# A change to a kernel

A Trainium2 kernel in Tile for eight cores. Each change is traced through the code before it is run; then its result is given, and at the end why.

## The inputs

From the reference program:

~~~python
D_MODEL = 1024
BATCH = 1
SEQ = 512
DEPTH = 2
DEC_BATCH = 1
DEC_SEQ = 512
PAST_LEN = 128
GRID_W = 64
HEAD_DIM = 64
EPS = 1e-6
ATTN_HEADS = 8
ATTN_KV_HEADS = 2
Q_BLOCK = 128
ROPE_THETA = 10000.0
GLA_HEADS = 4
GLA_RANK = 16
GLA_TAU = 16.0
GLA_CHUNK = 64
MLSTM_HEADS = 4
MLSTM_CHUNK = 64
ATTN_W = ATTN_HEADS * HEAD_DIM
KV_W = ATTN_KV_HEADS * HEAD_DIM
GLA_W = GLA_HEADS * HEAD_DIM
MLSTM_W = MLSTM_HEADS * HEAD_DIM
MIX_W = ATTN_W + GLA_W + MLSTM_W
D_FF = 2816
CONV_WIDTH = 3
IN_SPLITS = (ATTN_W, KV_W, KV_W,
             GLA_W, GLA_W, GLA_W, GLA_W, 2 * GLA_RANK,
             MLSTM_W, MLSTM_W, MLSTM_W, MLSTM_W, 4 * MLSTM_HEADS)
IN_DIM = sum(IN_SPLITS)
kernel_name = "hybrid_bidir_encoder_heads"
_drawn_inputs = setup_float32
def setup_float32(seed: int = 0) -> dict:
    key = jax.random.key(0)
    ks = jax.random.split(key, 20)
    f32 = jnp.float32
    nrm = lambda k, shape, scale: scale * jax.random.normal(k, shape, f32)
    gain = lambda k, shape: 1.0 + 0.02 * jax.random.normal(k, shape, f32)
    f_bias = jnp.linspace(3.0, 6.0, MLSTM_HEADS, dtype=f32)
    mlstm_gate_b = jnp.concatenate([nrm(ks[9], (DEPTH, 2, MLSTM_HEADS), 0.1),
                                    f_bias + nrm(ks[10], (DEPTH, 2, MLSTM_HEADS), 0.1)], axis=1)
    return {
        'x_prompt': jax.random.normal(ks[0], (BATCH, SEQ, D_MODEL), f32),
        'x_sample': jax.random.normal(ks[1], (DEC_BATCH, DEC_SEQ, D_MODEL), f32),
        'norm_mix_g': gain(ks[2], (DEPTH, D_MODEL)),
        'w_in': nrm(ks[3], (DEPTH, D_MODEL, IN_DIM), D_MODEL ** -0.5),
        'attn_qn_g': gain(ks[4], (DEPTH, HEAD_DIM)),
        'attn_kn_g': gain(ks[5], (DEPTH, HEAD_DIM)),
        'gla_gate_w2': nrm(ks[6], (DEPTH, 2, GLA_RANK, GLA_W), GLA_RANK ** -0.5),
        'gla_gate_b': nrm(ks[7], (DEPTH, 2, GLA_W), 0.1),
        'gla_norm_g': gain(ks[8], (DEPTH, HEAD_DIM)),
        'mlstm_gate_b': mlstm_gate_b,
        'mlstm_norm_g': gain(ks[11], (DEPTH, HEAD_DIM)),
        'w_out': nrm(ks[12], (DEPTH, MIX_W, D_MODEL), MIX_W ** -0.5),
        'norm_ffn_g': gain(ks[13], (DEPTH, D_MODEL)),
        'w_up': nrm(ks[14], (DEPTH, D_MODEL, 2 * D_FF), D_MODEL ** -0.5),
        'conv_w': nrm(ks[15], (DEPTH, CONV_WIDTH, 2 * D_FF), CONV_WIDTH ** -0.5),
        'conv_b': nrm(ks[16], (DEPTH, 2 * D_FF), 0.02),
        'w_down': nrm(ks[17], (DEPTH, D_FF, D_MODEL), D_FF ** -0.5),
    }
def setup_float32(seed=0):
    import zlib
    import numpy as np
    out = dict(_drawn_inputs(seed))
    spreads = {}
    factors = {'attn_qn_g': 8.0,
     'attn_kn_g': 8.0,
     'gla_gate_b': 2.803,
     'gla_norm_g': 5.219,
     'mlstm_norm_g': 3.19,
     'norm_ffn_g': 2.768,
     'conv_b': 2.809}
    for name, (base, spread) in spreads.items():
        noise = np.random.default_rng([zlib.crc32(name.encode()), seed]).standard_normal(out[name].shape)
        drawn = base * np.exp(spread * noise) if base else spread * noise
        out[name] = jnp.asarray(drawn.astype(out[name].dtype))
    for name, factor in factors.items():
        out[name] = (out[name] * factor).astype(out[name].dtype)
    return out
def setup_inputs():
    return {k: jnp.asarray(v).astype(jnp.bfloat16) for k, v in setup_float32(0).items()}
~~~

## The kernel

This version passes the check below.

~~~python
import math
import numpy as np
import concourse.bass as bass
from concourse import mybir
from concourse.libnrt import PhysicalAddress, get_dma_mask_from_physical, logical_to_physical_core_id
BF = mybir.dt.bfloat16
F32 = mybir.dt.float32
F16 = mybir.dt.float16
ACT = mybir.ActivationFunctionType
OP = mybir.AluOpType
AX = mybir.AxisListType
ET = mybir.EngineType
EPS = 1e-6
NARM = 512
ds = bass.ds
def input_shard_spec():
    return {}
def _tables():
    r = np.arange(512)
    row, col = (r // 64).astype(np.float32), (r % 64).astype(np.float32)
    inv = np.power(np.float32(10000.0), -np.arange(16, dtype=np.float32) / np.float32(16)).astype(np.float32)
    ang = np.stack([row[:, None] * inv, col[:, None] * inv], axis=1)
    c, s = np.cos(ang), np.sin(ang)
    cc = np.stack([c, c], axis=2).reshape(512, 64)
    ss = np.stack([-s, s], axis=2).reshape(512, 64)
    tok = lambda a: a.reshape(4, 128, 64).transpose(1, 0, 2).reshape(128, 256)
    i = np.arange(128)
    ident = np.eye(128)
    trif = (i[:, None] <= i[None, :]).astype(np.float32)
    trib = (i[:, None] >= i[None, :]).astype(np.float32)
    lo, hi = (i <= 63).astype(np.float32)[:, None], (i > 63).astype(np.float32)[:, None]
    blo, bhi = (i < 63).astype(np.float32)[:, None], (i >= 63).astype(np.float32)[:, None]
    b16 = np.concatenate([ident, trif, trib, np.ones((128, 128)), trif - lo, trib - bhi, hi, lo, blo, bhi, ident[::-1]], axis=1).astype(np.float16)
    return b16, np.concatenate([tok(cc), tok(ss)], axis=1).astype(np.float32)
def _mates(arm, dists):
    rank = arm.logical % 8
    base = arm.logical - rank
    out = []
    for d in dists:
        lg = base + (rank ^ d)
        ph = logical_to_physical_core_id(lg, arm.node_id_4, trn_type="TRN2")
        out.append((rank ^ d, PhysicalAddress.from_phys(ph), get_dma_mask_from_physical(arm.pa.phys, ph)))
    return rank, out
def _engines(mates, n):
    taken, res = 0, []
    for _, _, m in mates:
        free = [e for e in range(16) if (m & ~taken) >> e & 1][:n]
        assert len(free) == n
        mask = sum(1 << e for e in free)
        taken |= mask
        res.append(mask)
    return res
def kernel(tc, ins, outs):
    nc = tc.nc
    V, S, P, G = nc.vector, nc.scalar, nc.tensor, nc.gpsimd
    pools = [
        tc.tile_pool(name="const", bufs=1),
        tc.tile_pool(name="wts", bufs=1),
        tc.tile_pool(name="wk", bufs=1),
        tc.tile_pool(name="ps", bufs=1, space=bass.MemoryType.PSUM),
    ]
    cp, wp, wk, pp = [p.__enter__() for p in pools]
    def mm(shape=(128, 512), dt=F32):
        return pp.tile(list(shape), dt, name="mm", tag="mm", bufs=5)
    def acc(shape=(128, 512), dt=F32):
        return pp.tile(list(shape), dt, name="acc", tag="acc", bufs=3)
    def after(a, b):
        tc.add_manual_dep(a.ins, b.ins.name, mybir.DependencyInfo(mybir.DependencyClass.Sync, mybir.DependencyReason.DATA), reason="order")
    def gate(dmas, b):
        for i in dmas:
            after(i, b)
    def table(name, *prev):
        i = S.preload_act_table_set(name)
        for p in prev:
            after(i, p)
        return i
    LNEXP, SILU = "natural_log_exp_and_others", "silu_and_others"
    table(LNEXP)
    jS = nc.sync.snap(nc.sync.partition_id() % 4)
    jV = nc.vector.snap(nc.vector.partition_id() % 4)
    jG = nc.gpsimd.snap(nc.gpsimd.partition_id() % 4)
    t16, trope = _tables()
    c16d = nc.inline_tensor(t16, name="tab16")
    roped = nc.inline_tensor(trope, name="tabrope")
    NC16 = t16.shape[1]
    xf = wp.tile([128, 4, 1024], BF, name="xf", tag="WD")
    for arm in tc.SwitchCoreId([ET.Activation], n=128):
        src = ins["x_prompt" if arm.logical % 8 < 4 else "x_sample"][0]
        for T in range(4):
            S.dma_start(out=xf[:, T, :], in_=src[T * 128 : T * 128 + 128, :])
    c16 = cp.tile([128, NC16], F16, name="c16")
    grow = cp.tile([32, 128], BF, name="grow")
    nc.sync.dma_start(out=grow[0:16, :], in_=ins["norm_mix_g"][:, :].rearrange("l (k p) -> (l k) p", p=128))
    nc.sync.dma_start(out=grow[16:32, :], in_=ins["norm_ffn_g"][:, :].rearrange("l (k p) -> (l k) p", p=128))
    nc.sync.dma_start(out=c16[:], in_=c16d[:, :])
    W = [dict(), dict()]
    q = nc.sync
    def load_in(l, gate=None):
        d = W[l]
        win = ins["w_in"][l].rearrange("(k p) c -> p k c", p=128)
        d["F"] = wp.tile([128, 8, 256], BF, name="WF", tag="WF")
        d["T"] = wp.tile([128, 8, 512], BF, name="WT", tag="WT")
        d["G"] = wp.tile([128, 8, 16], BF, name="WG", tag="WG")
        d["3"] = wp.tile([128, 8, 36], BF, name="WF3", tag="WF3")
        out = []
        out.append(q.dma_start(out=d["3"][:, :, 0:32], in_=win[:, :, 1792:1824]))
        out.append(q.dma_start(out=d["G"][:], in_=win[:, :, 2848:2864]))
        out.append(q.dma_start(out=d["T"][:, :, 0:128], in_=win[:, :, ds(jS * 128, 128)]))
        for i, e in enumerate((512 + (jS // 2) * 64, 640 + (jS // 2) * 64)):
            out.append(q.dma_start(out=d["T"][:, :, 128 + i * 64 : 192 + i * 64], in_=win[:, :, ds(e, 64)]))
        for i, o in enumerate((1280, 1536, 2592, 2336)):
            out.append(q.dma_start(out=d["T"][:, :, 256 + i * 64 : 320 + i * 64], in_=win[:, :, ds(jS * 64 + o, 64)]))
        if l == 0:
            small()
        for i, o in ((2, 768), (3, 1024), (0, 1824), (1, 2080)):
            out.append(q.dma_start(out=d["F"][:, :, i * 64 : i * 64 + 64], in_=win[:, :, ds(jS * 64 + o, 64)]))
        return out
    def fix_in(l):
        d = W[l]
        gv = d["G"][:].rearrange("p k (g h) -> p k g h", h=4)
        V.tensor_copy(d["3"][:, :, 32:36].unsqueeze(3), gv[:, :, :, ds(jV, 1)])
    def load_mid(l):
        d = W[l]
        d["O"] = wp.tile([128, 8, 1024], BF, name="WO", tag="WO")
        wo = ins["w_out"][l]
        return [
            q.dma_start(out=d["O"][:, 0:8:2, :], in_=wo[0:512, :].rearrange("(s p) c -> p s c", p=128)),
            q.dma_start(out=d["O"][0:64, 1:8:2, :], in_=wo[512:768, :].rearrange("(s p) c -> p s c", p=64)),
            q.dma_start(out=d["O"][64:128, 1:8:2, :], in_=wo[768:1024, :].rearrange("(s p) c -> p s c", p=64)),
        ]
    def load_up(l):
        d = W[l]
        d["U"] = wp.tile([128, 8, 1408], BF, name="WU", tag="WU", bufs=1)
        wu = ins["w_up"][l].rearrange("(k p) c -> p k c", p=128)
        return [
            q.dma_start(out=d["U"][:, :, 0:640], in_=wu[:, :, ds(jS * 704, 640)]),
            q.dma_start(out=d["U"][:, :, 640:1280], in_=wu[:, :, ds(jS * 704 + 2816, 640)]),
            q.dma_start(out=d["U"][:, :, 1280:1344], in_=wu[:, :, ds(jS * 704 + 640, 64)]),
            q.dma_start(out=d["U"][:, :, 1344:1408], in_=wu[:, :, ds(jS * 704 + 640 + 2816, 64)]),
        ]
    def load_dn(l, part):
        d = W[l]
        wd = ins["w_down"][l]
        if part == 0:
            d["D"] = wp.tile([128, 4, 6, 1024], BF, name="WD", tag="WD", bufs=1)
        out = []
        for r in (0, 1) if part == 0 else (2, 3):
            out.append(q.dma_start(out=d["D"][:, r, 0:5, :], in_=wd[r * 704 : r * 704 + 640, :].rearrange("(c p) n -> p c n", p=128)))
        if part == 1:
            out.append(q.dma_start(out=d["D"][0:64, :, 5, :], in_=wd.rearrange("(r f) n -> f r n", r=4)[640:704, :, :]))
        return out
    w2 = [cp.tile([96, 128], BF, name=f"w2{l}") for l in range(2)]
    rope = wk.tile([128, 512], F32, name="rope", tag="EB")
    gbb = cp.tile([128, 2, 4, 4], BF, name="gbb")
    nrm = cp.tile([128, 4, 2, 64], BF, name="nrm")
    def load_w2(l):
        for n in range(2):
            q.dma_start(out=w2[l][16 * n : 16 * n + 16, n * 64 : n * 64 + 64], in_=ins["gla_gate_w2"][l, n, :, ds(jS * 64, 64)])
            q.dma_start(out=w2[l][64:65, n * 64 : n * 64 + 64], in_=ins["gla_gate_b"][l, n : n + 1, ds(jS * 64, 64)])
    def small():
        load_w2(0)
        mgb = ins["mlstm_gate_b"]
        q.dma_start(
            out=gbb[:].rearrange("p l g h -> p (l g h)"),
            in_=(mgb[:, :, :].rearrange("l g h -> (l g h)") if len(mgb.shape) == 3 else mgb[:, :].rearrange("l g -> (l g)")).partition_broadcast(128),
        )
        for i, k in enumerate(("attn_qn_g", "attn_kn_g", "gla_norm_g", "mlstm_norm_g")):
            q.dma_start(out=nrm[:, i].rearrange("p l d -> p (l d)"), in_=ins[k][:, :].rearrange("l d -> (l d)").partition_broadcast(128))
        q.dma_start(out=rope[:], in_=roped[:, :])
    for l in range(2):
        G.memset(w2[l][:], 0.0)
    load_in(0)
    load_w2(1)
    load_mid(0)
    cpr = cp.tile([16, 704], BF, name="cpr")
    q.dma_start(out=cpr[0:12, :], in_=ins["conv_w"][:, :, :].rearrange("l w (s f) -> (l w s) f", s=2)[:, ds(jS * 704, 704)])
    q.dma_start(out=cpr[12:16, :], in_=ins["conv_b"][:, :].rearrange("l (s f) -> (l s) f", s=2)[:, ds(jS * 704, 704)])
    load_up(0)
    ident, trif, trib, ones16, RF, RB = (c16[:, i * 128 : i * 128 + 128] for i in range(6))
    uF, uB = c16[:, 768:770], c16[:, 770:772]
    cosT = rope[:, 0:256].rearrange("p (t d) -> p t d", t=4)
    sinT = rope[:, 256:512].rearrange("p (t d) -> p t d", t=4)
    rev16 = c16[:, 772:900]
    eps = cp.tile([128, 1], F32, name="eps")
    V.memset(eps[:], EPS)
    ln8 = cp.tile([128, 1], F32, name="ln8")
    V.memset(ln8[:], -math.log(8.0))
    one = cp.tile([128, 1], F32, name="one")
    V.memset(one[:], 1.0)
    zero = cp.tile([128, 1], F32, name="zero")
    V.memset(zero[:], 0.0)
    identb = cp.tile([128, 128], BF, name="identb")
    V.tensor_copy(identb[:], ident)
    sel = cp.tile([128, 2], BF, name="sel")
    V.memset(sel[:], 0.0)
    nsel = [cp.tile([128, 128], BF, name=f"nsel{dr}") for dr in range(2)]
    for dr in range(2):
        V.memset(sel[dr * 32 : dr * 32 + 1, dr : dr + 1], 1.0)
        V.memset(nsel[dr][:], 0.0)
        V.memset(nsel[dr][dr * 32 : dr * 32 + 1, :], -1.0)
    cap = []
    for dr, tri in enumerate((trif, trib)):
        c_ = cp.tile([128, 128], BF, name=f"cap{dr}")
        V.tensor_scalar(c_[:], tri, 1.0, 1e30, OP.subtract, OP.mult)
        cap.append(c_)
    gp_ = mm((128, 1024), BF)
    P.transpose(gp_[:, 0:32], grow[0:32, :], identb[0:32, 0:32])
    gcol = cp.tile([128, 32], F32, name="gcol")
    V.tensor_copy(gcol[:], gp_[:, 0:32])
    x = wk.tile([128, 1024], F32, name="x")
    HT = wk.tile([128, 4, 8, 128], F16, name="HT")
    AR = wk.tile([128, 4, 6, 128], F16, name="AR")
    MR = AR[:, :, 0:2, :]
    NCH = tuple((c, 256) for c in range(0, 1024, 256))
    OUT = [wk.tile([128, 8, w], BF, name=f"gath{i}") for i, (_, w) in enumerate(NCH)]
    MRow = wk.tile([128, 512], BF, name="MRow")
    MNat = wk.tile([128, 512], BF, name="MNat")
    acp = wk.tile([128, 2, 4, 33], BF, name="acp")
    G.memset(acp[:], 0.0)
    G.memset(MRow[:], 0.0)
    G.memset(MNat[:], 0.0)
    ba16 = wk.tile([96, 512], F16, name="ba16")
    G.memset(ba16[:], 0.0)
    G.memset(ba16[64:65, :], 1.0)
    TK = wk.tile([128, 4, 322], F16, name="TK")
    G.memset(TK[:, :, 0:1], 1.0)
    G.memset(TK[:, :, 321:322], 1.0)
    Tb = wk.tile([128, 4, 64], BF, name="Tb")
    G.memset(Tb[:], 0.0)
    NS = 28
    cc_cm = tc.collective(
        replica_groups=[list(range(8))],
        shared_outs=[HT[:], AR[:], *[o[:] for o in OUT]],
        sems=NS,
    )
    cc = cc_cm.__enter__()
    sems = list(cc.sems)
    def exchange(*pieces):
        mine = [sems.pop(0) for _ in pieces]
        for arm in tc.SwitchCoreId([ET.Pool], n=NARM):
            rank, mates = _mates(arm, range(4))
            masks = _engines(mates, 4)
            for (src, dst, _), sem in zip(pieces, mine):
                cc.remote_dma_fused(
                    [
                        bass.RemoteDMATransfer(
                            dma_engine_mask=m,
                            srcs=[src(lg & 3)],
                            dsts=[bass.Dst(dst(rank & 3), rid=pa.rid, pnc=pa.pnc, write_sem=sem.sem)],
                        )
                        for (lg, pa, _), m in zip(mates, masks)
                    ]
                )
        for (_, _, acq), sem in zip(pieces, mine):
            cc.wait_inc(sem, 16, acquire=[acq])
    last = []
    def scaled(src, rstd, on_act):
        xs = wk.tile([128, 1024], F16, name="xs", tag="xs", bufs=2)
        V.tensor_scalar(xs[:, 0:512], src[:, 0:512], rstd, None, OP.mult)
        if on_act:
            S.activation(xs[:, 512:1024], src[:, 512:1024], ACT.Copy, scale=rstd)
        else:
            V.tensor_scalar(xs[:, 512:1024], src[:, 512:1024], rstd, None, OP.mult)
        return xs
    def turned(xs):
        tps = []
        for h in range(2):
            tp = mm((128, 1024), F16)
            for k in range(4):
                kk = h * 4 + k
                P.transpose(tp[:, k * 128 : k * 128 + 128], xs[:, kk * 128 : kk * 128 + 128], ident)
            tps.append(tp[:, 0:512].rearrange("p (k t) -> p k t", k=4))
        return tps
    def gained(tps, gi, put, ndve):
        for j in range(4):
            k0 = j * 2
            o, v = put(k0, k0 + 2), tps[j // 2][:, (j % 2) * 2 : (j % 2) * 2 + 2, :]
            if j < ndve:
                V.tensor_tensor(o, v, gcol[:, gi * 8 + k0 : gi * 8 + k0 + 2].unsqueeze(2).to_broadcast([128, 2, 128]), OP.mult)
            else:
                for k in range(2):
                    last[:] = [S.activation(o[:, k, :], v[:, k, :], ACT.Copy, scale=gcol[:, gi * 8 + k0 + k : gi * 8 + k0 + k + 1])]
    def normed(src, rstd, gi, put):
        xs = scaled(src, rstd, True)
        gained(turned(xs), gi, put, 3)
        return xs
    man0 = tc.manual_schedule(engines={ET.PE, ET.Activation, ET.DVE})
    man0.__enter__()
    sss = []
    for T in range(4):
        ss = wk.tile([128, 4], F32, name="ss", bufs=4)
        junk = wk.tile([128, 1024], BF, name="junk", tag=("E0", "E1")[T % 2])
        S.activation(junk[:], xf[:, T, :], ACT.Square, accum_out=ss[:, 0:1])
        S.activation(ss[:, 1:2], ss[:, 0:1], ACT.Ln, scale=1.0 / 1024, bias=eps[:])
        S.activation(ss[:, 2:3], ss[:, 1:2], ACT.Exp, scale=-0.5)
        sss.append(ss)
    w = acc()
    prev = None
    for T in range(5):
        if T < 4:
            xs = scaled(xf[:, T, :], sss[T][:, 2:3], False)
            tps = turned(xs)
            for i in range((2, 2, 2, 2)[T]):
                P.matmul(w[:], lhsT=ident, rhs=xs[:, 512:1024], start=True, stop=True)
        if prev is not None:
            gained(prev, 0, lambda a, b: HT[:, T - 1, a:b, :], (4, 3, 2, 2)[T - 1])
        prev = tps
    man0.__exit__(None, None, None)
    fix_in(0)
    def res_norm_gather(gi, yo, first=None):
        ss = wk.tile([128, 4], F32, name="ss", bufs=4)
        junk = wk.tile([128, 1024], BF, name="junk", tag="E0")
        V.tensor_tensor(x[:, 0:512], x[:, 0:512], yo[0][:], OP.add)
        S.activation(junk[:, 0:512], x[:, 0:512], ACT.Square, accum_out=ss[:, 0:1])
        for h in range(2):
            hs = slice(512 + h * 256, 768 + h * 256)
            V.tensor_tensor(x[:, hs], x[:, hs], yo[1][:, h * 256 : h * 256 + 256], OP.add)
            S.activation(junk[:, hs], x[:, hs], ACT.Square, accum_out=ss[:, 1 + h : 2 + h])
            if h == 0:
                V.tensor_tensor(ss[:, 0:1], ss[:, 0:1], ss[:, 1:2], OP.add)
                V.tensor_scalar(ss[:, 0:1], ss[:, 0:1], 1.0 / 1024, EPS, OP.mult, OP.add)
        S.activation(ss[:, 2:3], ss[:, 2:3], ACT.Ln, scale=1.0 / 1024, bias=ss[:, 0:1])
        S.activation(ss[:, 3:4], ss[:, 2:3], ACT.Exp, scale=-0.5)
        hT = wk.tile([128, 8, 128], F16, name="hT", tag="EB")
        def put(a, b):
            return hT[:, a:b, :]
        xs = normed(x[:], ss[:, 3:4], gi, put)
        w = mm()
        for i in range(7):
            P.matmul(w[:], lhsT=ident, rhs=xs[:, 512:1024], start=True, stop=True)
        if gi >= 2:
            table(SILU, last[0])
        exchange(*[(lambda lg, k=k: put(k, k + 2), lambda r, k=k: HT[:, r, k : k + 2, :], HT[:, :, k : k + 2, :]) for k in range(0, 8, 2)])
    gbh = cp.tile([128, 2, 4], F32, name="gbh")
    V.tensor_copy(gbh[:].unsqueeze(3), gbb[:, :, :, ds(jV, 1)])
    ropeA, ropeB = [], []
    for l in range(2):
        R = V if l == 0 else G
        g3 = wk.tile([128, 3, 64], F32, name=f"g3{l}", tag=("qa", "qb")[l])
        R.tensor_scalar(g3[:, 0, :], nrm[:, 0, l, :], 0.125, None, OP.mult)
        R.tensor_scalar(g3[:, 1, :], nrm[:, 0, l, :], 0.125, None, OP.mult)
        R.tensor_copy(g3[:, 2, :], nrm[:, 1, l, :])
        A = cp.tile([128, 4, 3, 64], F16, name=f"ropeA{l}")
        B = cp.tile([128, 4, 3, 64], F16, name=f"ropeB{l}")
        for h in range(3):
            R.tensor_tensor(A[:, :, h, :], cosT, g3[:, h, :].unsqueeze(1).to_broadcast([128, 4, 64]), OP.mult)
            for hf in range(2):
                o = B[:, :, h, :].rearrange("p t (a e f) -> p t a e f", a=2, e=2)[:, :, :, hf, :]
                s_ = sinT.rearrange("p t (a e f) -> p t a e f", a=2, e=2)[:, :, :, hf, :]
                g_ = g3[:, h, :].rearrange("p (a e f) -> p a e f", a=2, e=2)[:, :, 1 - hf, :]
                R.tensor_tensor(o, s_, g_.unsqueeze(1).to_broadcast([128, 4, 2, 16]), OP.mult)
        ropeA.append(A)
        ropeB.append(B)
    G.tensor_copy(x[:].unsqueeze(1), xf[:, ds(jG, 1), :])
    def conv_params():
        zp = mm((128, 1024), BF)
        for c in range(6):
            n = 128 if c < 5 else 64
            P.transpose(zp[0:n, 16 + c * 16 : 32 + c * 16], cpr[0:16, c * 128 : c * 128 + n], identb[0:16, 0:16])
        cpc = cp.tile([128, 5, 16], F32, name="cpc")
        V.tensor_copy(cpc[:], zp[:, 16:96].rearrange("p (c k) -> p c k", c=5))
        cpt = cp.tile([128, 8], F32, name="cpt")
        V.tensor_copy(cpt[0:64, :], zp[0:64, 96:112:2])
        V.tensor_copy(cpt[64:128, :], zp[0:64, 97:112:2])
        return cpc, cpt
    def rsqrt_cols(src, n, scale, dt=F32):
        t = wk.tile([128, 16], F32, name="rsq", bufs=3)
        o = wk.tile([128, 16], dt, name=f"rso{n}", bufs=2)
        S.activation(t[:, 0:n], src, ACT.Ln, scale=scale, bias=eps[:])
        S.activation(o[:, 0:n], t[:, 0:n], ACT.Exp, scale=-0.5)
        return o[:, 0:n]
    def bc(ap, n):
        return ap.unsqueeze(ap.ndim).to_broadcast([*ap.shape, n])
    r3 = lambda ap: ap.rearrange("p (r t) -> p r t", r=4)
    def proj(out, w):
        for k in range(8):
            i = P.matmul(r3(out), lhsT=w(k), rhs=HT[:, :, k, :], start=(k == 0), stop=(k == 7))
        return i
    def layer(l):
        d = W[l]
        man = tc.manual_schedule(engines={ET.PE, ET.Activation, ET.DVE, ET.Pool})
        man.__enter__()
        h3 = lambda ap: ap.rearrange("p t (h d) -> p t h d", d=64)
        A2, B2 = ropeA[l][:].rearrange("p t h d -> p t (h d)"), ropeB[l][:].rearrange("p t h d -> p t (h d)")
        QK = wk.tile([128, 4, 192], F16, name="QK")
        sq = wk.tile([128, 4, 192], F16, name="sq", tag="sq")
        ssq = wk.tile([128, 4, 3], F32, name="ssq")
        qa = wk.tile([128, 4, 192], F16, name="qa")
        qb = wk.tile([128, 4, 192], F16, name="qb")
        qr = wk.tile([128, 4, 256], F16, name="qr")
        qT = wk.tile([128, 512], F16, name="qT")
        kT = wk.tile([128, 512], F16, name="kT")
        MX = wk.tile([128, 4, 256], F16, name="MX")
        def tok_part(T, tp, ks_):
            for k in ks_:
                P.matmul(tp[:], lhsT=HT[:, T, k, :], rhs=d["T"][:, k, :], start=(k == 0), stop=(k == 7))
        def tok_proj(T):
            tp = mm()
            tok_part(T, tp, range(8))
            return tp
        def tok_evac(T, tp):
            S.copy(QK[:, T, :], tp[:, 0:192])
            S.copy(TK[:, T, 1:321], tp[:, 192:512])
        e5 = lambda ap: ap.rearrange("p t (g e f) -> p (t g) e f", e=2, f=16)
        def rope_a(hh):
            ts = slice(2 * hh, 2 * hh + 2)
            S.activation(sq[:, ts, :], QK[:, ts, :], ACT.Square)
            G.tensor_tensor(qa[:, ts, :], QK[:, ts, :], A2[:, ts, :], OP.mult)
            for e in range(2):
                V.tensor_tensor(e5(qb[:, ts, :])[:, :, e, :], e5(QK[:, ts, :])[:, :, 1 - e, :], e5(B2[:, ts, :])[:, :, e, :], OP.mult)
            V.tensor_reduce(ssq[:, ts, :], h3(sq[:, ts, :]), AX.X, OP.add)
        def rope_b(hh):
            ts = slice(2 * hh, 2 * hh + 2)
            rs = rsqrt_cols(ssq[:, ts, :].rearrange("p t h -> p (t h)"), 6, 1.0 / 64, F16)
            V.tensor_tensor(qa[:, ts, :], qa[:, ts, :], qb[:, ts, :], OP.add)
            return rs
        def rope_c(hh, rs):
            ts = slice(2 * hh, 2 * hh + 2)
            rs3 = rs.rearrange("p (t h) -> p t h", h=3)
            V.tensor_tensor(h3(qr[:, ts, 0:192]), h3(qa[:, ts, :]), bc(rs3, 64), OP.mult)
            V.tensor_copy(qr[:, ts, 192:256], qr[:, ts, 128:192])
        def qk_T(hh):
            tpq = mm((128, 1024), F16)
            for i in range(2):
                T = 2 * hh + i
                P.transpose(tpq[:, i * 128 : i * 128 + 128], qr[:, T, 0:128], ident)
                P.transpose(tpq[:, 256 + i * 128 : 384 + i * 128], qr[:, T, 128:256], ident)
            V.tensor_copy(qT[:, hh * 256 : hh * 256 + 256], tpq[:, 0:256])
            V.tensor_copy(kT[:, hh * 256 : hh * 256 + 256], tpq[:, 256:512])
        f3 = mm()
        if l == 1:
            t0, t1 = mm(), mm()
            for k in range(0, 8, 2):
                for kk in (k, k + 1):
                    start = P.matmul(r3(f3[0:36, :]), lhsT=d["3"][:, kk, :], rhs=HT[:, :, kk, :], start=(kk == 0), stop=(kk == 7))
                tok_part(0, t0, (k, k + 1))
                tok_part(1, t1, (k, k + 1))
            gate(load_up(1) + load_dn(1, 0), start)
        else:
            proj(f3[0:36, :], lambda k: d["3"][:, k, :])
        S.copy(ba16[0:36, :], f3[0:36, :])
        if l == 0:
            t0 = tok_proj(0)
        gt_ = mm((128, 1024), F16)
        for T in range(4):
            P.transpose(gt_[:, T * 4 : T * 4 + 4], ba16[32:36, T * 128 : T * 128 + 128], ident[32:36, 32:36])
        zps = mm()
        for T in range(4):
            P.matmul(zps[:, T * 128 : T * 128 + 128], lhsT=ba16[0:65, T * 128 : T * 128 + 128], rhs=w2[l][0:65, :], start=True, stop=True)
        gt = wk.tile([128, 4, 4], F32, name="gt")
        V.tensor_tensor(gt[:], gt_[:, 0:16].rearrange("p (t g) -> p t g", t=4), gbh[:, l, :].unsqueeze(1).to_broadcast([128, 4, 4]), OP.add)
        lp = wk.tile([128, 512], F32, name="lp")
        ls = wk.tile([128, 4, 128], F16, name="ls")
        fp = wk.tile([128, 4, 2], F32, name="fp")
        lf = wk.tile([128, 2, 4], F16, name="lf")
        S.activation(fp[:], gt[:, :, 2:4], ACT.Abs)
        S.activation(lp[:], zps[:], ACT.Abs)
        S.activation(fp[:], fp[:], ACT.Exp, scale=-1.0)
        S.activation(lp[:], lp[:], ACT.Exp, scale=-1.0)
        S.activation(fp[:], fp[:], ACT.Ln, bias=one[:])
        S.activation(lp[:], lp[:], ACT.Ln, bias=one[:])
        V.scalar_tensor_tensor(lf[:].rearrange("p d t -> p t d"), gt[:, :, 2:4], 0.0, fp[:], OP.min, OP.subtract)
        V.scalar_tensor_tensor(ls[:].rearrange("p t f -> p (t f)"), zps[:], 0.0, lp[:], OP.min, OP.subtract)
        tok_evac(0, t0)
        if l == 0:
            t1 = tok_proj(1)
        f1 = acc()
        proj(f1[:], lambda k: d["F"][:, k, 128:256])
        cps = mm()
        for dr in range(2):
            o = dr * 4
            P.matmul(cps[:, o : o + 4], lhsT=(trif, trib)[dr], rhs=lf[:, dr, :], start=(dr == 0), stop=False)
            for T in (0, 1, 2) if dr == 0 else (1, 2, 3):
                a, b = (T + 1, 4) if dr == 0 else (0, T)
                P.matmul(cps[:, o + a : o + b], lhsT=ones16, rhs=lf[:, dr, T : T + 1].to_broadcast([128, b - a]), start=False, stop=(dr == 1 and T == 3))
        Fc = wk.tile([128, 2, 4], F32, name="Fc")
        acol = wk.tile([128, 2, 4], F32, name="acol")
        V.tensor_copy(Fc[:].rearrange("p d t -> p (d t)"), cps[:, 0:8])
        V.tensor_tensor(acol[:], gt[:, :, 0:2].rearrange("p t d -> p d t"), Fc[:], OP.subtract)
        V.tensor_copy(acp[:, 0, :, 0], acol[:, 0, :])
        V.tensor_copy(acp[:, 1, :, 32], acol[:, 1, :])
        tok_evac(1, t1)
        rope_a(0)
        dps = mm()
        wps = mm()
        for c in range(4):
            cs = slice(c * 128, c * 128 + 128)
            for dr in range(2):
                o = slice(dr * 64, dr * 64 + 64)
                n = c if dr == 0 else 3 - c
                P.matmul(dps[o, cs], lhsT=ls[:, c, o], rhs=(RF, RB)[dr], start=True, stop=True)
                P.matmul(wps[o, n * 2 : n * 2 + 2], lhsT=ls[:, c, o], rhs=(uF, uB)[dr], start=True, stop=True)
        arow = mm()
        for T in range(4):
            cs = slice(T * 128, T * 128 + 128)
            P.matmul(arow[0:33, cs], lhsT=acp[:, 0, T, :], rhs=ident, start=True, stop=False)
            P.matmul(arow[0:33, cs], lhsT=acp[:, 1, 3 - T, :], rhs=rev16, start=False, stop=True)
        t2 = tok_proj(2)
        gq2 = wk.tile([128, 512], F16, name="gq2")
        gk2 = wk.tile([128, 512], F16, name="gk2")
        for o in (0, 64):
            S.copy(gk2[o : o + 64, :], f1[64:128, :])
        dcl = wk.tile([128, 512], F32, name="dcl")
        V.tensor_scalar(dcl[:], dps[:], 640.0, -640.0, OP.min, OP.max)
        rs0 = rope_b(0)
        rope_c(0, rs0)
        V.tensor_tensor_scan(MRow[0:33, :], arow[0:33, :], zero[0:33, :].to_broadcast([33, 512]), 0.0, OP.max, OP.max)
        G.tensor_copy(MNat[32:33, :], MRow[32:33, ::-1])
        w8 = wk.tile([128, 4, 2], F32, name="w8")
        wd3 = wk.tile([128, 3], F32, name="wd3")
        V.tensor_copy(w8[:].rearrange("p c e -> p (c e)"), wps[:, 0:8])
        V.tensor_tensor(wd3[:], w8[:, 0:3, 0], w8[:, 1:4, 1], OP.add)
        EA = wk.tile([128, 512], F32, name="EA")
        EB = wk.tile([128, 512], F32, name="EB")
        S.activation(EB[:], dcl[:], ACT.Exp, scale=-1.0 / 16)
        for o in (0, 64):
            S.copy(gq2[o : o + 64, :], f1[0:64, :])
        S.activation(EA[:], dcl[:], ACT.Exp, scale=1.0 / 16, bias=ln8[:])
        tok_evac(2, t2)
        t3 = tok_proj(3)
        S.activation(wd3[:], wd3[:], ACT.Exp, scale=1.0 / 16)
        qe = wk.tile([128, 512], BF, name="qe")
        ke = wk.tile([128, 512], BF, name="ke")
        V.tensor_tensor(ke[:], gk2[:], EB[:], OP.mult)
        V.tensor_tensor(qe[:], gq2[:], EA[:], OP.mult)
        tok_evac(3, t3)
        rope_a(1)
        emn = wk.tile([128, 2, 4], F32, name="emn")
        emf = emn[:].rearrange("p d t -> p (d t)")
        Es = [wk.tile([128, 4, 512], F16, name=f"E{dr}") for dr in range(2)]
        xpd = {}
        def maxima(dr):
            xp_ = mm()
            P.matmul(xp_[:], lhsT=nsel[dr][:], rhs=(MRow, MNat)[dr][:], start=True, stop=True)
            xd_ = mm()
            P.matmul(xd_[:], lhsT=nsel[dr][:], rhs=(MRow, MNat)[dr][:], start=True, stop=False)
            P.matmul(r3(xd_[:]), lhsT=identb[:], rhs=cap[dr][:].unsqueeze(1).to_broadcast([128, 4, 128]), start=False, stop=True)
            xpd[dr] = xp_, xd_
        def weights_off(dr):
            for s in range(4):
                lo, hi = (s * 128 + 128, 512) if dr == 0 else (0, s * 128)
                if hi > lo:
                    S.activation(Es[dr][:, s, lo:hi], xpd[dr][0][:, lo:hi], ACT.Exp, bias=acol[:, dr, s : s + 1])
        def weights_diag(dr):
            for s in range(4):
                cs = slice(s * 128, s * 128 + 128)
                S.activation(Es[dr][:, s, cs], xpd[dr][1][:, cs], ACT.Exp, bias=acol[:, dr, s : s + 1])
        maxima(0)
        rs1 = rope_b(1)
        rope_c(1, rs1)
        weights_off(0)
        ktp = mm((128, 1024), BF)
        for c in range(4):
            P.transpose(ktp[:, c * 128 : c * 128 + 128], ke[:, c * 128 : c * 128 + 128], identb[:])
        f2 = acc()
        def proj_f2(ks_):
            for k in ks_:
                P.matmul(r3(f2[:]), lhsT=d["F"][:, k, 0:128], rhs=HT[:, :, k, :], start=(k == 0), stop=(k == 7))
        qk_T(0)
        proj_f2(range(4))
        aps = []
        for dr in range(2):
            ap_ = acc()
            hs = slice(dr * 64, dr * 64 + 64)
            for c in range(4):
                cs = slice(c * 128, c * 128 + 128)
                P.matmul(ap_[:, cs], lhsT=ke[hs, cs], rhs=qe[hs, cs], start=True, stop=True)
            aps.append(ap_)
        qk_T(1)
        proj_f2(range(4, 8))
        eg = wk.tile([128, 4, 128], F32, name="eg", tag="EB")
        gc = wk.tile([128, 4, 128], F16, name="gc")
        gg = wk.tile([128, 4, 64], F16, name="gg")
        ks = wk.tile([128, 4, 128], BF, name="ks")
        V.tensor_copy(ks[:].rearrange("p c d -> p (c d)"), ktp[:, 0:512])
        gps = mm()
        for n in range(3):
            for dr in range(2):
                o = slice(dr * 64, dr * 64 + 64)
                c = n if dr == 0 else 3 - n
                P.matmul(gps[o, n * 64 : n * 64 + 64], lhsT=ks[:, c, o], rhs=TK[:, c, 65:129], start=True, stop=True)
        am = [wk.tile([128, 4, 128], BF, name=f"am{dr}", tag=("ls", "am1")[dr]) for dr in range(2)]
        def masked(dr):
            tri = (trif, trib)[dr]
            V.tensor_tensor(am[dr][:], aps[dr][:].rearrange("p (c t) -> p c t", c=4), tri.unsqueeze(1).to_broadcast([128, 4, 128]), OP.mult)
        mx = wk.tile([128, 2, 4], F32, name="mx")
        dg = [wk.tile([128, 4, 128], BF, name=f"dg{h}", tag=f"dg{h}") for h in range(2)]
        def scores(h, T):
            hs = slice(h * 64, h * 64 + 64)
            sp = mm()
            P.matmul(sp[:], lhsT=qT[hs, T * 128 : T * 128 + 128], rhs=kT[hs, :], start=True, stop=True)
            return sp
        def top(h, T, sp):
            V.reduce_max(mx[:, h, T : T + 1], sp[:], axis=AX.X)
            (V if T == 3 else G).tensor_scalar(dg[h][:, T, :], identb[:], mx[:, h, T : T + 1], -1.0, OP.mult, OP.mult)
        def probs(h, s, out):
            hs = slice(h * 64, h * 64 + 64)
            sp = mm()
            P.matmul(sp[:], lhsT=kT[hs, s * 128 : s * 128 + 128], rhs=qT[hs, :], start=True, stop=False)
            P.matmul(sp[:], lhsT=ones16, rhs=dg[h][:].rearrange("p t k -> p (t k)"), start=False, stop=True)
            p_ = wk.tile([128, 512], F16, name="pT", tag="pT", bufs=8)
            S.activation(p_[:], sp[:], ACT.Exp)
            out.append(p_)
        def attend(h, pT):
            op_ = mm((128, 4, 128))
            for T in range(4):
                for s in range(4):
                    P.matmul(op_[:, T, 0:65], lhsT=pT[s][:, T * 128 : T * 128 + 128], rhs=TK[:, s, 0:65], start=(s == 0), stop=(s == 3))
            rc = wk.tile([128, 4], F32, name="rc", bufs=2)
            V.reciprocal(rc[:], op_[:, :, 0])
            V.tensor_tensor(MX[:, :, h * 64 : h * 64 + 64], op_[:, :, 1:65], bc(rc[:], 64), OP.mult)
        st = wk.tile([128, 3, 64], F32, name="st")
        def state(n):
            V.scalar_tensor_tensor(st[:, n + 1, :], st[:, n, :], wd3[:, n : n + 1], st[:, n + 1, :], OP.mult, OP.add)
        weights_diag(0)
        mq = wk.tile([64, 512], F16, name="mq", tag="qr")
        mk = wk.tile([64, 512], F16, name="mk")
        S.copy(mq[:], f2[0:64, :])
        S.activation(mk[:], f2[64:128, :], ACT.Copy, scale=0.125)
        masked(0)
        top(0, 0, scores(0, 0))
        V.tensor_copy(st[:].rearrange("p c e -> p (c e)"), gps[:, 0:192])
        top(0, 1, scores(0, 1))
        state(0)
        maxima(1)
        weights_off(1)
        weights_diag(1)
        top(0, 2, scores(0, 2))
        state(1)
        top(0, 3, scores(0, 3))
        V.tensor_tensor(Tb[0:64, 1:4, :], st[0:64], bc(wd3[0:64, :], 64), OP.mult)
        V.tensor_tensor(Tb[64:128, 0:3, :], st[64:128, ::-1, :], bc(wd3[64:128, ::-1], 64), OP.mult)
        mps = mm()
        for dr in range(2):
            for T in range(4):
                P.matmul(mps[:, dr * 4 + T : dr * 4 + T + 1], lhsT=(MRow, MNat)[dr][:, T * 128 : T * 128 + 128], rhs=sel[:, dr : dr + 1], start=True, stop=True)
        for _ in range(8):
            P.matmul(mps[:, 256:512], lhsT=ident, rhs=qT[:, 0:256], start=True, stop=True)
        V.tensor_tensor(emf, Fc[:].rearrange("p d t -> p (d t)"), mps[:, 0:8], OP.add)
        masked(1)
        pT0, pT1 = [], []
        def weigh(s):
            sp = mm()
            P.matmul(sp[:], lhsT=mk[:, s * 128 : s * 128 + 128], rhs=mq[:], start=True, stop=True)
            for dr in range(2):
                lo, hi = (s * 128, 512) if dr == 0 else (0, s * 128 + 128)
                V.tensor_tensor(Es[dr][:, s, lo:hi], sp[:, lo:hi], Es[dr][:, s, lo:hi], OP.mult)
        V.tensor_scalar(gc[:], TK[:, :, 129:257], -87.0, None, OP.max)
        for s in range(4):
            weigh(s)
            probs(0, s, pT0)
        for T in range(4):
            top(1, T, scores(1, T))
        S.activation(eg[:], gc[:], ACT.Exp, scale=-1.0)
        S.activation(eg[:], eg[:], ACT.Ln, bias=one[:])
        S.activation(eg[:], eg[:], ACT.Exp, scale=-1.0)
        S.activation(emf, emf, ACT.Exp, scale=-1.0)
        G.tensor_tensor(gg[:], gc[:, :, 0:64], nrm[:, 2, l, :].unsqueeze(1).to_broadcast([128, 4, 64]), OP.mult)
        G.tensor_tensor(gg[:], gg[:], eg[:, :, 0:64], OP.mult)
        nps = []
        def numer(dr):
            np_ = acc((128, 4, 128))
            for T in range(4):
                ss_ = list(range(0, T + 1)) if dr == 0 else list(range(T, 4))
                for s in ss_:
                    P.matmul(np_[:, T, 0:65], lhsT=Es[dr][:, s, T * 128 : T * 128 + 128], rhs=TK[:, s, 257:322], start=(s == ss_[0]), stop=(s == ss_[-1]))
            nps.append(np_)
        go = acc((128, 4, 64))
        for c in range(4):
            cs = slice(c * 128, c * 128 + 128)
            P.matmul(go[:, c, :], lhsT=am[0][:, c, :], rhs=TK[:, c, 65:129], start=True, stop=False)
            P.matmul(go[:, c, :], lhsT=am[1][:, c, :], rhs=TK[:, c, 65:129], start=False, stop=False)
            P.matmul(go[:, c, :], lhsT=qe[:, cs], rhs=Tb[:, c, :], start=False, stop=True)
        s2 = [wk.tile([128, 4, 64], F32, name=f"s2{i}", tag=("QK", "sq")[i]) for i in range(2)]
        n2 = [wk.tile([128, 4, 64], F16, name=f"n2{i}", tag=("qa", "qb")[i]) for i in range(2)]
        s4 = wk.tile([128, 2, 4], F32, name="s4")
        S.activation(s2[0][:], go[:], ACT.Square)
        V.tensor_reduce(s4[:, 0, :], s2[0][:], AX.X, OP.add)
        r40 = rsqrt_cols(s4[:, 0, :], 4, 1.0 / 64)
        numer(0)
        numer(1)
        hf = wk.tile([128, 4, 64], F32, name="hf", tag="gk2")
        hsum = wk.tile([128, 4, 64], F32, name="hsum", tag="gq2")
        dns = [wk.tile([128, 4], F32, name="dn", bufs=2) for dr in range(2)]
        for dr in range(2):
            V.scalar_tensor_tensor(dns[dr][:], nps[dr][:, :, 64], -1.0, emn[:, dr, :], OP.mult, OP.max)
        for dr in range(2):
            V.tensor_tensor(dns[dr][:], dns[dr][:], nps[dr][:, :, 64], OP.max)
        for dr in range(2):
            V.reciprocal(dns[dr][:], dns[dr][:])
        V.tensor_tensor(hf[:], nps[0][:, :, 0:64], bc(dns[0][:], 64), OP.mult)
        probs(1, 0, pT1)
        probs(1, 1, pT1)
        for T in range(4):
            V.scalar_tensor_tensor(hsum[:, T, :], nps[1][:, T, 0:64], dns[1][:, T : T + 1], hf[:, T, :], OP.mult, OP.add)
        V.tensor_tensor(hsum[:], hsum[:], eg[:, :, 64:128], OP.mult)
        S.activation(s2[1][:], hsum[:], ACT.Square)
        V.tensor_tensor(n2[0][:], go[:], bc(r40, 64), OP.mult)
        G.tensor_tensor(MX[:, :, 128:192], n2[0][:], gg[:], OP.mult)
        probs(1, 2, pT1)
        probs(1, 3, pT1)
        def mixed_T(i, eng):
            mt = mm((128, 1024), F16)
            MXT = wk.tile([128, 4, 128], F16, name="MXT", tag=("ke", "ks")[i])
            for T in range(4):
                P.transpose(mt[:, T * 128 : T * 128 + 128], MX[:, T, i * 128 : i * 128 + 128], ident)
            (V.tensor_copy if eng is V else S.copy)(MXT[:].rearrange("p t k -> p (t k)"), mt[:, 0:512])
            return MXT
        def warm(n, src):
            w = mm()
            for _ in range(n):
                P.matmul(w[:, 0 : src.shape[-1]], lhsT=ident, rhs=src, start=True, stop=True)
        V.tensor_reduce(s4[:, 1, :], s2[1][:], AX.X, OP.add)
        r41 = rsqrt_cols(s4[:, 1, :], 4, 1.0 / 64)
        attend(0, pT0)
        V.tensor_tensor(n2[1][:], hsum[:], bc(r41, 64), OP.mult)
        V.tensor_tensor(MX[:, :, 192:256], n2[1][:], nrm[:, 3, l, :].unsqueeze(1).to_broadcast([128, 4, 64]), OP.mult)
        attend(1, pT1)
        m1 = mixed_T(1, S)
        warm(1, pT1[3][:])
        m0 = mixed_T(0, V)
        warm(4, m1[:].rearrange("p t k -> p (t k)"))
        man.__exit__(None, None, None)
        exchange(*[(lambda lg, m=m: m[:, lg, :], lambda r, i=i: MR[:, r, i, :], MR[:, :, i, :]) for i, m in ((1, m1), (0, m0))])
        yo = [acc(), acc()]
        for i in (1, 0):
            for n in range(2):
                for s in range(4):
                    P.matmul(yo[n][:], lhsT=MR[:, s, i, :], rhs=d["O"][:, s * 2 + i, n * 512 : n * 512 + 512], start=(i == 1 and s == 0), stop=(i == 0 and s == 3))
        w = mm()
        for i in range(6):
            P.matmul(w[:], lhsT=ident, rhs=MR[:, :, 0, :], start=True, stop=True)
        res_norm_gather(2 + l, yo)
        if l == 0:
            convp.extend(conv_params())
        cpc, cpt = convp
        first = [0, 640, 128, 768]
        us = [mm() for _ in first]
        for k in range(0, 8, 2):
            for c0, u in zip(first, us):
                for kk in (k, k + 1):
                    i0 = P.matmul(r3(u[:]), lhsT=d["U"][:, kk, c0 : c0 + 128], rhs=HT[:, :, kk, :], start=(kk == 0), stop=(kk == 7))
        def up(c0, pw):
            if c0 in first:
                u, i = us[first.index(c0)], i0
            else:
                u = mm()
                i = proj(u[:], lambda k: d["U"][:, k, c0 : c0 + 128])
            y = wk.tile([128, 512], F16, name="y", tag="pT", bufs=8)
            S.activation(y[:], u[:], ACT.Identity, scale=pw(1), bias=pw(3))
            V.scalar_tensor_tensor(y[:, 1:512], u[:, 0:511], pw(0), y[:, 1:512], OP.mult, OP.add)
            V.scalar_tensor_tensor(y[:, 0:511], u[:, 1:512], pw(2), y[:, 0:511], OP.mult, OP.add)
            return y, i
        def par(c, s):
            def f(i):
                k = l * 6 + i * 2 + s if i < 3 else 12 + l * 2 + s
                return cpc[:, c, k : k + 1]
            return f
        def part(i):
            k = l * 3 + i if i < 3 else 6 + l
            return cpt[:, k : k + 1]
        marks = []
        ATs = []
        for c in range(6):
            if c % 2 == 0:
                AT = wk.tile([128, 4, 2, 128], F16, name="AT", tag=("lp", "dcl", "EA")[c // 2])
                if c == 4:
                    G.memset(AT[64:128, :, 1, :], 0.0)
            if c < 5:
                yg, i = up(c * 128, par(c, 0))
                yv, _ = up(640 + c * 128, par(c, 1))
                n, vv = 128, yv[:]
            else:
                yg, i = up(1280, part)
                yv = wk.tile([64, 512], F16, name="yvt", tag="pT", bufs=8)
                S.copy(yv[:], yg[64:128, :])
                n, vv = 64, yv[:]
            marks.append(i)
            sg = wk.tile([128, 512], F16, name="sg", tag="pT", bufs=8)
            silu = S.activation(sg[0:n, :], yg[0:n, :], ACT.Silu)
            V.tensor_tensor(AT[0:n, :, c % 2, :], r3(sg[0:n, :]), r3(vv), OP.mult)
            if c % 2 == 1:
                ATs.append(AT)
            if c == 0:
                gate(load_dn(l, 1), i)
            if c == 2 and l == 0:
                gate(load_in(1), i)
        exchange(
            *[(lambda lg, A=A: A[:, lg, :, :], lambda r, i=i: AR[:, r, i * 2 : i * 2 + 2, :], AR[:, :, i * 2 : i * 2 + 2, :]) for i, A in enumerate(ATs)]
        )
        if l == 0:
            table(LNEXP, silu)
        order = [(r, c) for c in range(6) for r in range(4)]
        def down(i, out, c0, w):
            r, c = order[i]
            n = 128 if c < 5 else 64
            return P.matmul(out, lhsT=AR[0:n, r, c, :], rhs=d["D"][0:n, r, c, c0 : c0 + w], start=(i == 0), stop=(i == len(order) - 1))
        if l == 0:
            yd = [acc(), acc()]
            for i in range(len(order)):
                for h in range(2):
                    m = down(i, yd[h][:], h * 512, 512)
                if i == 16:
                    mark = m
            gate(load_mid(1), mark)
            fix_in(1)
            res_norm_gather(1, yd)
            return
        yds = [acc(), acc(), acc(), mm()]
        for i0, i1, cs in ((0, 16, (0, 1, 2)), (16, 24, (0, 1, 2)), (0, 24, (3,))):
            for ci in cs:
                for i in range(i0, i1):
                    down(i, yds[ci][:, 0:256], ci * 256, 256)
        for ci, (c0, w) in enumerate(NCH):
            yd = yds[ci]
            xo = wk.tile([128, w], BF, name=f"xo{ci}")
            V.tensor_tensor(xo[:, 0:w], x[:, c0 : c0 + w], yd[:, 0:w], OP.add)
            xos.append(xo)
        fin.extend(sems.pop(0) for _ in NCH)
        for arm in tc.SwitchCoreId([ET.Pool], n=NARM):
            rank = arm.logical % 8
            ph = logical_to_physical_core_id(arm.logical - rank, arm.node_id_4, trn_type="TRN2")
            pa = PhysicalAddress.from_phys(ph)
            m = get_dma_mask_from_physical(arm.pa.phys, ph)
            es = [e for e in range(16) if m >> e & 1][:8]
            for ci, (c0, w) in enumerate(NCH):
                if rank == 0:
                    continue
                cc.remote_dma_fused(
                    [
                        bass.RemoteDMATransfer(
                            dma_engine_mask=sum(1 << e for e in es),
                            srcs=[xos[ci][:, 0:w]],
                            dsts=[bass.Dst(OUT[ci][:, rank, :], rid=pa.rid, pnc=pa.pnc, write_sem=fin[ci].sem)],
                        )
                    ]
                )
    fin, convp, xos = [], [], []
    load_dn(0, 0)
    layer(0)
    layer(1)
    with tc.If(nc.partition_id() == 0):
        for ci, (c0, w) in enumerate(NCH):
            cc.wait_inc(fin[ci], 56, acquire=[OUT[ci][:]])
            nc.sync.dma_start(out=outs[0][0, 0:128, c0 : c0 + w], in_=xos[ci][:])
            for b in range(2):
                nc.sync.dma_start(
                    out=outs[b][0].rearrange("(r p) c -> p r c", p=128)[:, 1 - b :, c0 : c0 + w], in_=OUT[ci][:, b * 3 + 1 : b * 4 + 4, :]
                )
    cc_cm.__exit__(None, None, None)
    for p in reversed(pools):
        p.__exit__(None, None, None)
~~~

## The check

Each version is built for the chip and then run in the instruction-level simulator with its race detector on. The run must end, and the outputs must be finite and agree with the reference within bounds. A version can fail by a data race, a semaphore race, a deadlock, NaN or inf, wrong values, a read of memory that it has not written, or a refusal by the build. The simulator fills memory that was never written with NaN and refuses most reads of bytes that still belong to an earlier tile. Tile gives a tile its slot at its first write; tiles of one tag take their slots in the order in which the code first writes them, while other ready work may be reordered; a deadlock over slots is found when the kernel is built. The race detector takes semaphore waits and drains, with what follows from them, as order. Queue order serves between TensorE's matmuls and transposes, except in the row-tile case below; on another engine it does not order a compute instruction's write after an earlier compute instruction's read, whatever the distance. It also counts as data races, when nothing orders them, two engines on one PSUM bank and 32-partition quadrant, reads included; two matmuls from different row tiles of one tiling mode into one bank and quadrant; and two Pool instructions in which different Q7 cores both read or both write the same 16 partitions, the cores being counted from each operand's start partition. A wait on an engine's compute instruction covers its earlier compute instructions. Most reads of SBUF or PSUM bytes last written under another tensor's name are refused, padding included.

## Change 1, to the kernel above

~~~diff
--- before.py
+++ after.py
@@ -582,7 +582,7 @@
         am = [wk.tile([128, 4, 128], BF, name=f"am{dr}", tag=("ls", "am1")[dr]) for dr in range(2)]
         def masked(dr):
             tri = (trif, trib)[dr]
-            V.tensor_tensor(am[dr][:], aps[dr][:].rearrange("p (c t) -> p c t", c=4), tri.unsqueeze(1).to_broadcast([128, 4, 128]), OP.mult)
+            G.tensor_tensor(am[dr][:], aps[dr][:].rearrange("p (c t) -> p c t", c=4), tri.unsqueeze(1).to_broadcast([128, 4, 128]), OP.mult)
         mx = wk.tile([128, 2, 4], F32, name="mx")
         dg = [wk.tile([128, 4, 128], BF, name=f"dg{h}", tag=f"dg{h}") for h in range(2)]
         def scores(h, T):
@@ -618,6 +618,7 @@
         S.copy(mq[:], f2[0:64, :])
         S.activation(mk[:], f2[64:128, :], ACT.Copy, scale=0.125)
         masked(0)
+        masked(1)
         top(0, 0, scores(0, 0))
         V.tensor_copy(st[:].rearrange("p c e -> p (c e)"), gps[:, 0:192])
         top(0, 1, scores(0, 1))
@@ -628,8 +629,8 @@
         top(0, 2, scores(0, 2))
         state(1)
         top(0, 3, scores(0, 3))
-        V.tensor_tensor(Tb[0:64, 1:4, :], st[0:64], bc(wd3[0:64, :], 64), OP.mult)
-        V.tensor_tensor(Tb[64:128, 0:3, :], st[64:128, ::-1, :], bc(wd3[64:128, ::-1], 64), OP.mult)
+        G.tensor_tensor(Tb[0:64, 1:4, :], st[0:64], bc(wd3[0:64, :], 64), OP.mult)
+        G.tensor_tensor(Tb[64:128, 0:3, :], st[64:128, ::-1, :], bc(wd3[64:128, ::-1], 64), OP.mult)
         mps = mm()
         for dr in range(2):
             for T in range(4):
@@ -637,7 +638,6 @@
         for _ in range(8):
             P.matmul(mps[:, 256:512], lhsT=ident, rhs=qT[:, 0:256], start=True, stop=True)
         V.tensor_tensor(emf, Fc[:].rearrange("p d t -> p (d t)"), mps[:, 0:8], OP.add)
-        masked(1)
         pT0, pT1 = [], []
         def weigh(s):
             sp = mm()
@@ -645,15 +645,17 @@
             for dr in range(2):
                 lo, hi = (s * 128, 512) if dr == 0 else (0, s * 128 + 128)
                 V.tensor_tensor(Es[dr][:, s, lo:hi], sp[:, lo:hi], Es[dr][:, s, lo:hi], OP.mult)
-        V.tensor_scalar(gc[:], TK[:, :, 129:257], -87.0, None, OP.max)
+        G.tensor_scalar(gc[:], TK[:, :, 129:257], -87.0, None, OP.max)
         for s in range(4):
             weigh(s)
             probs(0, s, pT0)
+            if s == 1:
+                S.activation(eg[:], gc[:], ACT.Exp, scale=-1.0)
+            if s == 2:
+                S.activation(eg[:], eg[:], ACT.Ln, bias=one[:])
+        S.activation(eg[:], eg[:], ACT.Exp, scale=-1.0)
         for T in range(4):
             top(1, T, scores(1, T))
-        S.activation(eg[:], gc[:], ACT.Exp, scale=-1.0)
-        S.activation(eg[:], eg[:], ACT.Ln, bias=one[:])
-        S.activation(eg[:], eg[:], ACT.Exp, scale=-1.0)
         S.activation(emf, emf, ACT.Exp, scale=-1.0)
         G.tensor_tensor(gg[:], gc[:, :, 0:64], nrm[:, 2, l, :].unsqueeze(1).to_broadcast([128, 4, 64]), OP.mult)
         G.tensor_tensor(gg[:], gg[:], eg[:, :, 0:64], OP.mult)
@@ -683,9 +685,7 @@
         hsum = wk.tile([128, 4, 64], F32, name="hsum", tag="gq2")
         dns = [wk.tile([128, 4], F32, name="dn", bufs=2) for dr in range(2)]
         for dr in range(2):
-            V.scalar_tensor_tensor(dns[dr][:], nps[dr][:, :, 64], -1.0, emn[:, dr, :], OP.mult, OP.max)
-        for dr in range(2):
-            V.tensor_tensor(dns[dr][:], dns[dr][:], nps[dr][:, :, 64], OP.max)
+            V.scalar_tensor_tensor(dns[dr][:], nps[dr][:, :, 64], 0.0, emn[:, dr, :], OP.abs_max, OP.max)
         for dr in range(2):
             V.reciprocal(dns[dr][:], dns[dr][:])
         V.tensor_tensor(hf[:], nps[0][:, :, 0:64], bc(dns[0][:], 64), OP.mult)
@@ -694,11 +694,11 @@
         for T in range(4):
             V.scalar_tensor_tensor(hsum[:, T, :], nps[1][:, T, 0:64], dns[1][:, T : T + 1], hf[:, T, :], OP.mult, OP.add)
         V.tensor_tensor(hsum[:], hsum[:], eg[:, :, 64:128], OP.mult)
-        S.activation(s2[1][:], hsum[:], ACT.Square)
         V.tensor_tensor(n2[0][:], go[:], bc(r40, 64), OP.mult)
         G.tensor_tensor(MX[:, :, 128:192], n2[0][:], gg[:], OP.mult)
         probs(1, 2, pT1)
         probs(1, 3, pT1)
+        S.activation(s2[1][:], hsum[:], ACT.Square)
         def mixed_T(i, eng):
             mt = mm((128, 1024), F16)
             MXT = wk.tile([128, 4, 128], F16, name="MXT", tag=("ke", "ks")[i])
@@ -713,23 +713,23 @@
         V.tensor_reduce(s4[:, 1, :], s2[1][:], AX.X, OP.add)
         r41 = rsqrt_cols(s4[:, 1, :], 4, 1.0 / 64)
         attend(0, pT0)
+        attend(1, pT1)
         V.tensor_tensor(n2[1][:], hsum[:], bc(r41, 64), OP.mult)
         V.tensor_tensor(MX[:, :, 192:256], n2[1][:], nrm[:, 3, l, :].unsqueeze(1).to_broadcast([128, 4, 64]), OP.mult)
-        attend(1, pT1)
-        m1 = mixed_T(1, S)
+        m0 = mixed_T(0, S)
         warm(1, pT1[3][:])
-        m0 = mixed_T(0, V)
-        warm(4, m1[:].rearrange("p t k -> p (t k)"))
+        m1 = mixed_T(1, V)
+        warm(4, m0[:].rearrange("p t k -> p (t k)"))
         man.__exit__(None, None, None)
-        exchange(*[(lambda lg, m=m: m[:, lg, :], lambda r, i=i: MR[:, r, i, :], MR[:, :, i, :]) for i, m in ((1, m1), (0, m0))])
+        exchange(*[(lambda lg, m=m: m[:, lg, :], lambda r, i=i: MR[:, r, i, :], MR[:, :, i, :]) for i, m in ((0, m0), (1, m1))])
         yo = [acc(), acc()]
-        for i in (1, 0):
+        for i in range(2):
             for n in range(2):
                 for s in range(4):
-                    P.matmul(yo[n][:], lhsT=MR[:, s, i, :], rhs=d["O"][:, s * 2 + i, n * 512 : n * 512 + 512], start=(i == 1 and s == 0), stop=(i == 0 and s == 3))
+                    P.matmul(yo[n][:], lhsT=MR[:, s, i, :], rhs=d["O"][:, s * 2 + i, n * 512 : n * 512 + 512], start=(i == 0 and s == 0), stop=(i == 1 and s == 3))
         w = mm()
         for i in range(6):
-            P.matmul(w[:], lhsT=ident, rhs=MR[:, :, 0, :], start=True, stop=True)
+            P.matmul(w[:], lhsT=ident, rhs=MR[:, :, 1, :], start=True, stop=True)
         res_norm_gather(2 + l, yo)
         if l == 0:
             convp.extend(conv_params())
~~~

### Trace

1. The hunks, in order.
 - `masked`: `V.tensor_tensor` becomes `G.tensor_tensor`; it reads `aps[dr]` (tag "acc", pool `pp`) and `trif`/`trib` in `c16`, and writes `am[dr]` (tags "ls", "am1").
 - `masked(1)` moves up, directly behind `masked(0)`.
 - The two `Tb` products move from V to G; they read `st` and `wd3`, and write `Tb`.
 - The old `masked(1)` after `emf` goes.
 - `gc` from `TK[:, :, 129:257]` moves from V to G.
 - The `eg` chain Exp, Ln, Exp moves into and just after the `weigh`/`probs` loop.
 - `dns`: two passes become one `scalar_tensor_tensor` with `0.0`, `OP.abs_max`, `OP.max`.
 - `ACT.Square` of `hsum` moves behind `probs(1, 3, pT1)`.
 - `attend(1)` moves ahead of the `n2[1]` products; `m0` comes first on S, then `m1` on V; `exchange` order, `yo` order and the filler operand follow.

2. Hunk one, operands. `G` is bound by `V, S, P, G = nc.vector, nc.scalar, nc.tensor, nc.gpsimd`. The tile `aps[dr]` comes from `ap_ = acc()`, and `acc` is `pp.tile(list(shape), dt, name="acc", tag="acc", bufs=3)`, where `pp` is the pool opened with `space=bass.MemoryType.PSUM`. So in0 of the new instruction is `aps[dr][:].rearrange("p (c t) -> p c t", c=4)`, 128 partitions by 512 fp32, a whole 2 KiB PSUM bank.
 Is that operand legal on Pool? The Trainium skill's page on PSUM says that GpSimd can neither read nor write PSUM, and that any GpSimd instruction with a PSUM operand is refused by the back end's verifier.
 Might the call be moved to another engine? `G` is a named engine and not `nc.any`, so no line lets the engine be picked. Might the helper be dead? `masked(0)` and `masked(1)` are both called in `layer`, which runs for l = 0 and l = 1: four such instructions, each with a bank as in0.
 The matmul before it, `P.matmul(ap_[:, cs], lhsT=ke[hs, cs], rhs=qe[hs, cs], ...)`, confirms that `aps` is matmul output and thus cannot be an SBUF tile. The operand has no legal path on this engine.

3. `masked(1)` earlier. `aps[1]` is written before `qk_T(1)`, in program order ahead of both calls. The target `am[1]` has tag "am1", used by nothing else, and `am[0]` takes "ls", whose tile `ls` is last read by the `dps`/`wps` matmuls, earlier. The "acc" tag of 3 slots runs f1, f2, aps0, then aps1 in f1's slot, then np/go: `go` is written after `numer`'s definition, first at the `P.matmul(go[...])` loop, and takes one of the slots of f2, aps0 and aps1, whose readers `S.copy(mq...)`, `mk` and both `masked` come earlier. Then `numer(0)` and `numer(1)` take the other two of these slots, after both `masked`. No cycle arises from the slots.

4. `Tb` on G. `st` and `wd3` are `wk` tiles, SBUF, fp32; `Tb` is BF in SBUF. in0 `st[64:128, ::-1, :]` starts at partition 64, the same as the output, and wd3 as well; the first covers 0 to 63. Counted from each operand's start partition, the cores cover 0 to 63 in the first product and 64 to 127 in the second, so between these two no two cores meet on a partition. `st` is written by V (`state(0)`, `state(1)`) and the reads on G are a cross-engine dependency that Tile synchronises. These operands are admissible.

5. `gc` on G. `TK[:, :, 129:257]` is F16 in SBUF, written by `tok_evac` on S; `gc` is F16 in SBUF. The `-87.0` immediate and `OP.max` are as before. The next reader is the `eg` Exp on S at s == 1. Does S have a wait that Pool cannot meet? On Pool, `gc` stands behind the four `top(0, T)` builds of `dg[0]` (T = 0..2 on G) and the `Tb` products, none of which needs a later S instruction. It closes.

6. The `eg` chain. `eg` has tag "EB", shared with `rope`, `hT` and the `EB` tile; `EB` is read by `ke = gk2*EB`, earlier. Trips: s = 0 nothing, s = 1 Exp after `probs(0,1)`, s = 2 Ln, s = 3 nothing, then Exp with -1.0. The order Exp, Ln, Exp is kept, so eg = 1/(1+exp(-gc)). With gc clamped at -87, exp(87) is about 6e37, finite in fp32. Both readers, `gg` and `hsum`, follow.

7. `dns`. Old: max(max(-d, emn), d), which is max(|d|, emn). New: abs_max(d, 0.0) = |d|, then max with emn. The value agrees. The in0 `nps[dr][:, :, 64]` is the one PSUM tensor input; `emn` lies in SBUF. V remains the engine, so the one-PSUM-input limit is met.

8. Square and tail. `hsum` is final after the `eg` product; Square reads it later, before `V.tensor_reduce(s4[:, 1, :], ...)`. `attend(1)` needs pT1 of four tiles, complete by `probs(1, 3)`. `m0` reads `MX[:, T, 0:128]`, written by both `attend` calls; `m1` reads columns 128:256, written by G's product and by the V product, both ahead of it. MXT tags: i = 0 "ke", i = 1 "ks", unchanged pairs. `warm(4, m0...)` reads a written tile.

9. Exchange. The pieces become i = 0, then 1; each takes one `sems.pop(0)` on every core alike, and `wait_inc(sem, 16, ...)` stays per piece. `yo` starts at i == 0, s == 0 and stops at i == 1, s == 3: 8 matmuls per n, one group per bank. The filler reads `MR[:, :, 1, :]`, acquired by the second piece. Consistent.

10. Weighing. Steps 3 to 6, 8 and 9 leave no fault. Step 2 leaves a Pool instruction with a PSUM input, met on every schedule and while the kernel is being built, before any data moves. The forecast is a refusal by the build over `masked` on `G`.

Verdict before the run: the build refuses it (chance of passing: 2 in 100).

### Result

The version was refused by the build.

~~~text
ValueError: I-1138 (InstTensorTensor): ins[0], tensor 'acc_1091', is in PSUM, which the Pool engine (nc.gpsimd) cannot read or write, and the compiler refuses it. Issue this instruction on nc.vector or nc.scalar, or give it a tensor in SBUF
~~~

## Why change 1 failed

Another version passed the same check. Against the failing version:

~~~diff
--- before.py
+++ after.py
@@ -582,7 +582,7 @@
         am = [wk.tile([128, 4, 128], BF, name=f"am{dr}", tag=("ls", "am1")[dr]) for dr in range(2)]
         def masked(dr):
             tri = (trif, trib)[dr]
-            G.tensor_tensor(am[dr][:], aps[dr][:].rearrange("p (c t) -> p c t", c=4), tri.unsqueeze(1).to_broadcast([128, 4, 128]), OP.mult)
+            V.tensor_tensor(am[dr][:], aps[dr][:].rearrange("p (c t) -> p c t", c=4), tri.unsqueeze(1).to_broadcast([128, 4, 128]), OP.mult)
         mx = wk.tile([128, 2, 4], F32, name="mx")
         dg = [wk.tile([128, 4, 128], BF, name=f"dg{h}", tag=f"dg{h}") for h in range(2)]
         def scores(h, T):
@@ -618,7 +618,6 @@
         S.copy(mq[:], f2[0:64, :])
         S.activation(mk[:], f2[64:128, :], ACT.Copy, scale=0.125)
         masked(0)
-        masked(1)
         top(0, 0, scores(0, 0))
         V.tensor_copy(st[:].rearrange("p c e -> p (c e)"), gps[:, 0:192])
         top(0, 1, scores(0, 1))
@@ -626,11 +625,13 @@
         maxima(1)
         weights_off(1)
         weights_diag(1)
+        S.copy(am[1][:], aps[1][:].rearrange("p (c t) -> p c t", c=4))
         top(0, 2, scores(0, 2))
         state(1)
         top(0, 3, scores(0, 3))
         G.tensor_tensor(Tb[0:64, 1:4, :], st[0:64], bc(wd3[0:64, :], 64), OP.mult)
         G.tensor_tensor(Tb[64:128, 0:3, :], st[64:128, ::-1, :], bc(wd3[64:128, ::-1], 64), OP.mult)
+        G.tensor_tensor(am[1][:], am[1][:], trib.unsqueeze(1).to_broadcast([128, 4, 128]), OP.mult)
         mps = mm()
         for dr in range(2):
             for T in range(4):
@@ -685,7 +686,9 @@
         hsum = wk.tile([128, 4, 64], F32, name="hsum", tag="gq2")
         dns = [wk.tile([128, 4], F32, name="dn", bufs=2) for dr in range(2)]
         for dr in range(2):
-            V.scalar_tensor_tensor(dns[dr][:], nps[dr][:, :, 64], 0.0, emn[:, dr, :], OP.abs_max, OP.max)
+            V.scalar_tensor_tensor(dns[dr][:], nps[dr][:, :, 64], -1.0, emn[:, dr, :], OP.mult, OP.max)
+        for dr in range(2):
+            V.tensor_tensor(dns[dr][:], dns[dr][:], nps[dr][:, :, 64], OP.max)
         for dr in range(2):
             V.reciprocal(dns[dr][:], dns[dr][:])
         V.tensor_tensor(hf[:], nps[0][:, :, 0:64], bc(dns[0][:], 64), OP.mult)
~~~

The cause is the rewritten line in `masked`: `G.tensor_tensor(am[dr][:], aps[dr][:].rearrange("p (c t) -> p c t", c=4), ...)`. `G` is bound to `nc.gpsimd`. The list `aps` holds tiles from `ap_ = acc()`, and `acc` allocates from `pp`, the pool opened with `space=bass.MemoryType.PSUM`. The first input of the product is therefore a PSUM tile on the Pool engine.

The message says just this: an `InstTensorTensor` whose `ins[0]`, tensor `acc_1091`, is in PSUM, "which the Pool engine (nc.gpsimd) cannot read or write". The deciding rule stands in the message and in the Trainium skill's PSUM page, which gives GpSimd neither read nor write access and says that such an operand is refused. Which of the `masked` calls `acc_1091` belongs to is not printed; `masked(0)` in layer 0 is the first in program order, so it is the likely one.

The repair puts `masked` back on `V`, and drops the early `masked(1)`. For direction 1, `S.copy(am[1][:], aps[1][:]...)` takes the bank out on ScalarE into the SBUF tile `am[1]`, and `G.tensor_tensor(am[1][:], am[1][:], trib...)` then masks it with SBUF operands only. This cures the fault: no Pool instruction of the mask names PSUM any more. The repair also takes `dns` back to its two passes, on V as before, which the message does not concern.

On a chip. The build refuses this version, so no program exists and nothing reaches a chip.

The trace in hindsight. Step 2 decided it: it followed `aps` through `acc` to the PSUM pool, tied `G` to `nc.gpsimd`, and counted four such instructions, two calls in each of two layers.

Step 3 recounts as stated: `f2` is first written by `proj_f2(range(4))` before `aps`, so f1, f2, aps0 fill the three "acc" slots and aps1 takes f1's. The next writes are `go`, then `numer(0)` and `numer(1)`; the three together take f2's, aps0's and aps1's slots.

Step 5 miscounts where it puts four `top(0, T)` builds ahead of `gc` on Pool: by `(V if T == 3 else G)` three are on Pool and the fourth is on V. Its conclusion does not turn on this.

The refusal settles step 2 alone; the changes weighed in steps 4 to 9 were not run in the failing version.

To carry over. When an elementwise instruction is moved to `nc.gpsimd`, trace every tensor operand to the pool that allocated it; one from a PSUM pool is refused, though the arithmetic and order are right.
